# A change to a kernel

A Trainium2 kernel in Tile for eight cores. Each change is traced through the code before it is run; then its result is given, and at the end why.

## The inputs

From the reference program:

~~~python
D_MODEL = 1024
BATCH = 1
SEQ = 1024
DEPTH = 2
N_META = 16
BLK = 128
PAD_LEAD = BLK - N_META
D_MIX = 2 * D_MODEL
N_MIXERS = 4
D_GROUP = D_MIX // N_MIXERS
HEAD_DIM = 64
N_HG = D_GROUP // HEAD_DIM
FOX_HEADS = N_HG
MLA_HEADS = N_HG
MLA_NOPE = HEAD_DIM
MLA_ROPE = 32
MLA_V = HEAD_DIM
MLA_Q_RANK = D_MODEL // 4
MLA_KV_RANK = D_MODEL // 8
DSA_HEADS = N_HG
DSA_KV = 2
IDX_HEADS = 8
IDX_DIM = 64
TOPK_MAX = 256
SWA_HEADS = N_HG
SWA_KV = 2
WINDOW = 128
REL_BUCKETS = 32
REL_MAX_DIST = 128
ROPE_BASE = 10000.0
LN_EPS = 1e-5
RMS_EPS = 1e-6
NEG = -1e30
ALPHA = (2 * DEPTH) ** 0.25
BETA = (8 * DEPTH) ** -0.25
VALUE_COLS = ('a_v', 'c_v', 'd_v')
D_IN = sum(s for _, s in IN_COLS)
kernel_name = 'hymba_fox_mla_dsa_swa_deepnorm'
_drawn_inputs = setup_float32
def setup_float32(seed: int = 0) -> dict:
    key = jax.random.key(0)
    ks = jax.random.split(key, 16)
    f32 = jnp.float32
    col_scale = jnp.asarray(np.concatenate(
        [np.full((s,), BETA if name in VALUE_COLS else 1.0, dtype=np.float32) for name, s in IN_COLS]))
    ukv_scale = jnp.concatenate([jnp.ones((MLA_HEADS, MLA_NOPE), f32),
                                 jnp.full((MLA_HEADS, MLA_V), BETA, f32)], axis=-1).reshape(-1)
    return {
        'x': jax.random.normal(ks[0], (BATCH, SEQ, D_MODEL), f32),
        'meta_tokens': jax.random.normal(ks[1], (N_META, D_MODEL), f32),
        'ln0_g': 1.0 + 0.02 * jax.random.normal(ks[2], (D_MODEL,), f32),
        'ln0_b': 0.02 * jax.random.normal(ks[3], (D_MODEL,), f32),
        'rel_bias': 0.5 * jax.random.normal(ks[4], (REL_BUCKETS, DSA_HEADS + SWA_HEADS), f32),
        'w_in': jax.random.normal(ks[5], (DEPTH, D_MODEL, D_IN), f32) * D_MODEL ** -0.5 * col_scale,
        'b_f': 1.0 + 0.1 * jax.random.normal(ks[6], (DEPTH, FOX_HEADS), f32),
        'mla_gq': 1.0 + 0.02 * jax.random.normal(ks[7], (DEPTH, MLA_Q_RANK), f32),
        'mla_gkv': 1.0 + 0.02 * jax.random.normal(ks[8], (DEPTH, MLA_KV_RANK), f32),
        'w_uq': jax.random.normal(ks[9], (DEPTH, MLA_Q_RANK, MLA_HEADS * (MLA_NOPE + MLA_ROPE)), f32) * MLA_Q_RANK ** -0.5,
        'w_ukv': jax.random.normal(ks[10], (DEPTH, MLA_KV_RANK, MLA_HEADS * (MLA_NOPE + MLA_V)), f32) * MLA_KV_RANK ** -0.5 * ukv_scale,
        'sinks': 0.5 * jax.random.normal(ks[11], (DEPTH, SWA_HEADS), f32),
        'w_out': jax.random.normal(ks[12], (DEPTH, D_MIX, D_MODEL), f32) * D_MIX ** -0.5 * BETA,
        'ln_g': 1.0 + 0.02 * jax.random.normal(ks[13], (DEPTH, D_MODEL), f32),
        'ln_b': 0.02 * jax.random.normal(ks[14], (DEPTH, D_MODEL), f32),
    }
def setup_float32(seed=0):
    import zlib
    import numpy as np
    out = dict(_drawn_inputs(seed))
    spreads = {}
    factors = {'meta_tokens': 8.0,
     'ln0_g': 2.778,
     'ln0_b': 2.973,
     'rel_bias': 8.0,
     'b_f': 8.0,
     'mla_gq': 8.0,
     'mla_gkv': 8.0,
     'w_uq': 6.925,
     'w_ukv': 4.798,
     'sinks': 8.0}
    for name, (base, spread) in spreads.items():
        noise = np.random.default_rng([zlib.crc32(name.encode()), seed]).standard_normal(out[name].shape)
        drawn = base * np.exp(spread * noise) if base else spread * noise
        out[name] = __import__('jax').numpy.asarray(drawn.astype(out[name].dtype))
    for name, factor in factors.items():
        out[name] = (out[name] * factor).astype(out[name].dtype)
    return out
def setup_inputs():
    return {k: jnp.asarray(v).astype(jnp.bfloat16) for k, v in setup_float32(0).items()}
~~~

## The kernel

This version passes the check below. Parts that the changes do not touch are left out, as marked.

~~~python
import math
from contextlib import ExitStack
import numpy as np
import ml_dtypes
import concourse.bass as bass
import concourse.tile as tile
from concourse import mybir
from concourse.kernels.custom_comms.mesh import tile_mesh_allgather_device, tile_mesh_alltoall_device
F32 = mybir.dt.float32
F16 = mybir.dt.float16
BF = mybir.dt.bfloat16
ALU = mybir.AluOpType
ACT = mybir.ActivationFunctionType
AX = mybir.AxisListType.X
GROUPS = [list(range(8))]
NB = 8
TOKS = 130
# ... lines 18 to 72 left out
def kernel(tc: tile.TileContext, ins: dict, outs: list) -> None:
# ... lines 74 to 77 left out
    hank = nc.dram_tensor("hankel_rows", [2, 384], F16)
    with ctx:
        cp = ctx.enter_context(tc.tile_pool(name="const", bufs=1))
        wp = ctx.enter_context(tc.tile_pool(name="weights", bufs=1))
        ap_ = ctx.enter_context(tc.tile_pool(name="acts", bufs=1))
        kp = ctx.enter_context(tc.tile_pool(name="work", bufs=1))
# ... lines 84 to 89 stand in the diff
        for e in list(live):
            for _ in range(e[1]):
                try:
                    next(e[0])
                except StopIteration:
                    live.remove(e)
                    break
def run(g):
    for _ in g:
        pass
def _body(tc, nc, pid, ins, outs, tabs, hank, cp, wp, apool, kp, sp, ps):
    V, S, G, T, Q = nc.vector, nc.scalar, nc.gpsimd, nc.tensor, nc.sync
    def bank(tag):
        return ps.tile([128, 512], F32, name=tag, tag=tag, bufs={"sm": 3, "p1": 2, "p2": 3}[tag])
    def sm():
        return bank("sm")
    def ctile(name, shape, dt):
        return cp.tile(shape, dt, name=name, tag=name)
    x_sb = kp.tile([128, 1024], BF, name="x_sb", tag="rl", bufs=2)
    xm_sb = kp.tile([2, 1024], BF, name="xm_sb", tag="rl", bufs=2)
    Q.dma_start(out=x_sb[:], in_=ins["x"][0, :, :])
    Q.dma_start(out=xm_sb[:], in_=ins["meta_tokens"][:, :])
    S.preload_act_table_set("natural_log_exp_and_others")
    def inv_sqrt(dst, src, t):
        S.activation(dst, src, ACT.Ln)
        S.activation(dst, dst, ACT.Exp, scale=-0.5)
        V.scalar_tensor_tensor(t, src, -0.5, dst, op0=ALU.mult, op1=ALU.mult)
        V.tensor_tensor(t, t, dst, op=ALU.mult)
        V.scalar_tensor_tensor(dst, t, 1.5, dst, op0=ALU.add, op1=ALU.mult)
    C = {}
    def load_const(k, dt):
        shp = list(tabs[k].shape)
        tag = {"ohcd": "of", "dmask": "rec"}.get(k)
        C[k] = kp.tile(shp, dt, name="c_" + k, tag=tag, bufs=2 if tag == "rec" else 1) if tag else ctile("c_" + k, shp, dt)
        Q.dma_start(out=C[k][:], in_=tabs[k][:, :])
    def wtile(name, shape, dt=BF):
        return wp.tile(shape, dt, name=name, tag=name)
# ... lines 127 to 131 left out
        Q.dma_start(out=WL[:], in_=w3[:, :, O_BCQ : O_BCQ + 416])
        Q.dma_start(out=WI[:], in_=w3[:, :, O_CIQ : O_CIQ + 584])
# ... lines 134 to 137 left out
    rows = {}
# ... lines 139 to 141 left out
        S.dma_start(out=vraw[r0 : r0 + n, :], in_=src)
        rows[key] = r0
# ... lines 144 to 151 left out
    H = apool.tile([128, 8, TOKS], F32, name="H", tag="H")
    xh = apool.tile([128, 8, TOKS], F16, name="xh", tag="xh")
    xl = apool.tile([128, 8, TOKS], F16, name="xl", tag="xl")
    def split(hi, lo, src):
        S.copy(hi, src)
        V.tensor_tensor(lo, src, hi, op=ALU.subtract)
    rope_own = ctile("rope_own", [32, 2, TOKS], F32)
    for h in range(2):
        Q.dma_start(out=rope_own[:, h, 0:128], in_=tabs["rope"][32 * h : 32 * h + 32, bass.ds(pid * 128, 128)])
        Q.dma_start(out=rope_own[:, h, 128:130], in_=tabs["rope"][32 * h : 32 * h + 32, bass.ds(pid * 2 + 1024, 2)])
    for k, dt in [("eye16", F16), ("eyeb", BF), ("flip16", F16), ("causT", BF), ("utri", F32), ("iota8", F32)]:
        load_const(k, dt)
    ones32 = ctile("ones32", [128, 128], F32)
# ... lines 165 to 167 left out
    def vcol(key, c=0):
# ... lines 169 to 172 left out
    for src, dst, n in ((x_sb, xn, 128), (xm_sb, xnm, 2)):
# ... lines 174 to 200 left out
    E = dict(locals())
    def setup2():
        idxm = ctile("idxm", [128, 1040], F32)
        Q.dma_start(out=idxm[:, 0:1024], in_=tabs["idxm"][:, bass.ds(1024 - pid * 128, 1024)])
        Q.dma_start(out=idxm[:, 1024:1040], in_=tabs["idxmeta"][:, :])
# ... lines 206 to 208 left out
        Q.dma_start(out=relb[:, 0:1], in_=ins["rel_bias"][:, bass.ds(pid, 1)])
        Q.dma_start(out=relb[:, 1:2], in_=ins["rel_bias"][:, bass.ds(pid + 8, 1)])
        sraw = ctile("sraw", [1, 4], BF)
        Q.dma_start(out=sraw[:, 0:2], in_=ins["sinks"][:, :].rearrange("l o -> o l"))
        Q.dma_start(out=sraw[:, 2:4], in_=ins["b_f"][:, :].rearrange("l o -> o l"))
        QK = {}
        for nm in ("Qa", "Ka", "Qc", "Kc", "Qd", "Kd", "QB1", "QB2", "KB1", "KB2", "QB31", "KB31", "KBP1"):
# ... lines 216 to 226 left out
        for nm in ("VB", "VBl"):
# ... lines 228 to 234 left out
        E.update(idxm=idxm, QK=QK, c256=c256, sinkv=sinkv)
# ... lines 236 to 243 left out
        Q.dma_start(out=hank[:, :].rearrange("(o a) b -> o a b", o=1), in_=hrow[:])
# ... lines 245 to 258 left out
        p0 = sm()
        T.matmul(p0[:, 0:4], lhsT=ones32[0:1, :], rhs=sraw32[:], start=True, stop=True)
        V.tensor_copy(sbc[:], p0[:, 0:4])
        E.update(HK=HK, HM=HM, HMM=HMM, sbc=sbc)
        yield
    E["setup2"] = setup2()
    for l in range(2):
        with tc.manual_schedule(engines={mybir.EngineType.PE, mybir.EngineType.DVE, mybir.EngineType.Activation}):
            _layer(tc, nc, pid, ins, outs, l, E, W)
# ... lines 268 to 279 stand in the diff
        tile_mesh_allgather_device(tc, dst, src, "R p f -> S p R f", replica_groups=GROUPS, stream=stream)
    XA = apool.tile([128, 8, 8, TOKS], F16, name="XA", tag="XA")
    gather(XA[:].rearrange("p r c t -> p r (c t)"), xh[:].rearrange("p c t -> p (c t)"), "x")
    WX = wtile("WX", [128, 8, 128])
# ... lines 284 to 287 left out
    def load_mid(l_):
        w = ins["w_in"][l_, :, :].rearrange("(k p) n -> p k n", p=128)
        WH = wtile("WH", [128, 8, 6 * 64])
        WV = wtile("WV", [128, 8, 193])
        grp = (pid // 4) * 64
        Q.dma_start(out=WH[:, :, 0:64], in_=w[:, :, bass.ds(pid * 64 + O_AQ, 64)])
        Q.dma_start(out=WH[:, :, 64:128], in_=w[:, :, bass.ds(pid * 64 + O_AK, 64)])
        Q.dma_start(out=WV[:, :, 0:64], in_=w[:, :, bass.ds(pid * 64 + O_AV, 64)])
        Q.dma_start(out=WV[:, :, 64:128], in_=w[:, :, bass.ds(grp + O_CV, 64)])
        Q.dma_start(out=WV[:, :, 128:192], in_=w[:, :, bass.ds(grp + O_DV, 64)])
        Q.dma_start(out=WV[:, :, 192:193], in_=w[:, :, bass.ds(pid + O_AF, 1)])
        Q.dma_start(out=WH[:, :, 256:320], in_=w[:, :, bass.ds(pid * 64 + O_DQ, 64)])
        Q.dma_start(out=WH[:, :, 320:384], in_=w[:, :, bass.ds(grp + O_DK, 64)])
        Q.dma_start(out=WH[:, :, 128:192], in_=w[:, :, bass.ds(pid * 64 + O_CQ, 64)])
        Q.dma_start(out=WH[:, :, 192:256], in_=w[:, :, bass.ds(grp + O_CK, 64)])
        UQ = wtile("UQ", [128, 2, 128])
        Q.dma_start(out=UQ[:, :, 0:96], in_=ins["w_uq"][l_, :, :].rearrange("(k p) n -> p k n", p=128))
        UKV = wtile("UKV", [128, 192])
        Q.dma_start(out=UKV[:, 64:192], in_=ins["w_ukv"][l_, :, :])
        return {"WH": WH, "WV": WV, "UQ": UQ, "UKV": UKV}
# ... lines 308 to 310 left out
        for i, (o1, o2) in enumerate(((O_AG, O_BG), (O_CG, O_DG))):
# ... lines 312 to 324 left out
    def own(lhs, M, lo=True, tag="sm"):
# ... lines 326 to 345 left out
    for g in range(4):
        p = own(lambda k: WI[:, k, 128 * g : 128 + 128 * g], 128, first, "p2")
        for hh in range(2):
            h = 2 * g + hh
            src = p[64 * hh : 64 * hh + 64, 0:128]
# ... lines 351 to 353 left out
    for i in range(16):
        T.matmul(p[:, 0:8], lhsT=(xh if i < 8 else xl)[:, i % 8, 0:128], rhs=WI[:, i % 8, 576:584], start=(i == 0), stop=(i == 15))
    iw = sp.tile([128, 8], F32, name="iw", tag="iw")
    V.tensor_copy(iw[:], p[:, 0:8])
    PLB = kp.tile([128, 6, TOKS], F16, name="PLB", tag="PL")
    PAB = apool.tile([128, 8, 6, TOKS], F16, name="PAB", tag="PA")
    def latents():
        raws = []
        for c in range(3):
            p = own(lambda k: WL[:, k, 128 * c : 128 * c + 128], 128)
            raw = kp.tile([128, TOKS], F32, name="raw", tag="raw", bufs=3)
# ... lines 365 to 377 stand in the diff
            nt = kp.tile([128, TOKS], F32, name="nt", tag="sq", bufs=2)
            inv_sqrt(rstd[:], ms[:], nt[:])
            for c in chunks:
                nr = kp.tile([128, TOKS], F32, name="nr", tag="nr", bufs=2)
# ... lines 382 to 390 stand in the diff
    if not first:
        for nm, r in (("Qa", 96), ("Qd", 64), ("Qc", 64)):
            G.memset(QK[nm][r : r + 2, :], 0.0)
    WG = []
    def setup():
        if first:
            next(E["setup2"])
            yield
    def fullcols(A, c, j):
        if j < 2:
            return A[:, 4 * j : 4 * j + 4, c, 0:128]
# ... lines 402 to 405 left out
    def scoring():
        for h in range(8):
            rl = kp.tile([128, 1040], F32, name="rl", tag="rl", bufs=2)
            for j in range(3):
                n = 512 if j < 2 else 16
                o = bank("p2")
                T.matmul(o[:, 0:n], lhsT=IQ[:, h, :], rhs=fullcols(PAI, 0, j), start=True, stop=not first)
                if first:
                    T.matmul(o[:, 0:n], lhsT=IQ[0:64, h, :], rhs=fullcols(PAI[0:64], 1, j), start=False, stop=True)
                S.activation(rl[:, dcols(j)], o[:, 0:n], ACT.Relu)
            V.scalar_tensor_tensor(sc[:], rl[:], iw[:, h : h + 1], (idxm if h == 0 else sc)[:], op0=ALU.mult, op1=ALU.add)
            yield
    Qt, Kt = {}, {}
    for nm in "acd":
# ... lines 420 to 422 left out
    def proj(nm):
        i = "acd".index(nm)
        for j in range(3):
            p = bank("sm")
            n = 512 if j < 2 else 16
            for k in range(8):
                T.matmul(p[:, 0:n], lhsT=WH[:, k, 128 * i : 128 * i + 128], rhs=fullcols(XA, k, j), start=(k == 0), stop=(k == 7))
            S.mul(Qt[nm][0:64, dcols(j)], p[0:64, 0:n], 0.125)
            S.copy(Kt[nm][0:64, dcols(j)], p[64:128, 0:n])
            yield
# ... lines 433 to 439 left out
    def projv():
        V.memset(fl[:], 0.0)
        V.tensor_copy(XM[:].rearrange("p c (r t) -> p r c t", t=2), XA[:, :, :, 128:130])
        for b0 in range(0, 9, 2):
            p = bank("sm")
            nb = min(2, 9 - b0)
            M = 128 if b0 < 8 else 16
            for u in range(nb):
                for k in range(8):
                    T.matmul(p[0:M, 193 * u : 193 * u + 193], lhsT=tokblk(XA, k, b0 + u), rhs=WV[:, k, :], start=(k == 0), stop=(k == 7))
            pv = p[0:M, 0 : 193 * nb].rearrange("p (u v) -> p u v", u=nb)
            for t in range(3):
                S.copy(VX[0:M, b0 : b0 + nb, t, 0:64], pv[:, :, 64 * t : 64 * t + 64])
# ... lines 453 to 474 stand in the diff
                T.matmul(p[0:2, 128 * b : 128 * b + 128], lhsT=pair[:, 4 * j + b, :], rhs=eye16[:], start=True, stop=True)
            (S.copy if j else V.tensor_copy)(dst[row : row + 2, 512 * j : 512 * j + 512], p[0:2, :])
        if meta:
# ... lines 478 to 483 stand in the diff
        V.scalar_tensor_tensor(ab[:], fl[:], -1.0, fl[:], op0=ALU.mult, op1=ALU.max)
        S.activation(ab[:], ab[:], ACT.Exp, scale=-1.0)
        S.activation(ab[:], ab[:], ACT.Ln, bias=1.0)
        lf = sp.tile([128, 9], F32, name="lf", tag="lf", bufs=1)
# ... lines 488 to 497 stand in the diff
        V.tensor_tensor_scan(inc[:], ones32[:, 0:9], tot[:], 0.0, op0=ALU.mult, op1=ALU.add)
# ... lines 499 to 509 stand in the diff
            n = 512 if j < 2 else 16
            d = dcols(j)
            p = sm()
            for i in range(4):
                T.matmul(p[:, 0:n], lhsT=UQ[:, i // 2, :], rhs=fullcols(PAB, i, j), start=(i == 0), stop=(i == 3))
            S.copy(QB1[0:64, d], p[0:64, 0:n])
            G.tensor_copy(QB2[0:64, d], QB1[0:64, d])
            V.tensor_tensor(QB1[64:128, d], p[0:64, 0:n], QB1[0:64, d], op=ALU.subtract)
            r1 = kp.tile([64, 512], F32, name="r1", tag="rec", bufs=2)
            r2 = kp.tile([64, 512], F32, name="r2", tag="of")
            V.tensor_tensor(r1[0:32, 0:n], p[64:96, 0:n], C["rope"][0:32, d], op=ALU.mult)
# ... lines 521 to 546 left out
        for b0, nb in ((0, 4), (4, 4), (8, 1)):
            p = sm()
            M = 128 if b0 < 8 else 16
            for u in range(nb):
                for i in range(2):
                    T.matmul(p[0:M, 64 * u : 64 * u + 64], lhsT=tokblk(PAB, 4 + i, b0 + u), rhs=UKV[:, 128:192], start=(i == 0), stop=(i == 1))
            pv = p[0:M, 0 : 64 * nb].rearrange("p (u v) -> p u v", u=nb)
            S.copy(VB[0:M, b0 : b0 + nb, 0:64], pv)
            if first:
                V.tensor_tensor(VBl[0:M, b0 : b0 + nb, 0:64], pv, VB[0:M, b0 : b0 + nb, 0:64], op=ALU.subtract)
            yield
    MA = []
    def topk():
        bs = sp.tile([128, 16], F32, name="bs", tag="bs", bufs=1)
        mx8 = sp.tile([128, 8], F32, name="mx8", tag="mx8")
# ... lines 562 to 567 stand in the diff
        V.scalar_tensor_tensor(bs[:, 3:4], bs[:, 1:2], -0.0005, bs[:, 0:1], op0=ALU.mult, op1=ALU.add)
        V.reciprocal(bs[:, 6:7], bs[:, 2:3])
        V.tensor_scalar(bs[:, 7:8], bs[:, 2:3], 0.5**NB1, None, op0=ALU.mult)
        V.tensor_scalar(bs[:, 8:9], bs[:, 6:7], 2.0**NB1, None, op0=ALU.mult)
# ... lines 572 to 577 stand in the diff
            V.tensor_scalar(ge[:], y[:], mid[:], None, op0=ALU.is_ge, op1=ALU.add, accum_out=cnt[:, 0:1])
            V.tensor_scalar(cnt[:, 1:2], cnt[:, 0:1], 255.5, 0.5, op0=ALU.is_ge, op1=ALU.subtract)
            nm_ = sp.tile([128, 1], F32, name="mid", tag="mid")
            V.scalar_tensor_tensor(nm_[:], cnt[:, 1:2], step, mid[:], op0=ALU.mult, op1=ALU.add)
            return nm_
        mid = sp.tile([128, 1], F32, name="mid", tag="mid")
# ... lines 584 to 590 stand in the diff
        mid = sp.tile([128, 1], F32, name="mid", tag="mid")
# ... lines 592 to 598 stand in the diff
        for t, sg in ((lo_, -w2), (hi_, w2)):
            V.tensor_scalar(t[:], mid[:], sg, None, op0=ALU.add)
            V.tensor_scalar(t[:], t[:], bs[:, 7:8], bs[:, 9:10], op0=ALU.mult, op1=ALU.add)
# ... lines 602 to 607 stand in the diff
        oh = sp.tile([128, 8], F32, name="oh", tag="oh")
        V.tensor_scalar(oh[:], C["iota8"][:], cnt[:, 1:2], None, op0=ALU.is_equal)
        V.tensor_scalar(oh[:], oh[:], 3.0 * BIG, -3.0 * BIG, op0=ALU.mult, op1=ALU.add)
        V.tensor_tensor(oh[:], oh[:], mx8[:], op=ALU.add)
        V.reduce_max(bs[:, 4:5], oh[:], AX)
        V.tensor_tensor(lo_[:], lo_[:], bs[:, 4:5], op=ALU.max)
# ... lines 614 to 624 stand in the diff
        if True:
# ... lines 626 to 632 stand in the diff
                        T.matmul(
                            p[:, TOKS * (r - r0) : TOKS * (r - r0 + 1)], lhsT=WG[hf][:, k, r].rearrange("p b d -> p (b d)"),
                            rhs=(xh if i < 8 else xl)[:, k, :], start=(i == 0), stop=(i == n - 1),
                        )
                    yield
                th = kp.tile([128, 3 * TOKS], F32, name="th", tag="th")
                V.tensor_scalar(th[:, 0:w], p[:, 0:w], -80.0, None, op0=ALU.max)
                S.activation(th[:, 0:w], th[:, 0:w], ACT.Exp, scale=-1.0)
# ... lines 641 to 646 stand in the diff
    def alloc_ot():
        t = apool.tile([128, 6, 8, TOKS], F16, name="OTX", tag="PA")
        OTX.append(t)
        o1 = t[:, 0:ns].rearrange("p s r t -> p (s r t)").rearrange("p (r s t) -> p r s t", r=8, s=ns)
        m1 = t[:, 2 : 2 + ns].rearrange("p s r t -> p (s r t)").rearrange("p (r s t) -> p r s t", r=8, s=ns)
        o2, m2 = t[:, 4:5].rearrange("p s r t -> p r s t"), t[:, 5:6].rearrange("p s r t -> p r s t")
        if first:
            G.memset(o1[0:64, :, 1, :], 0.0)
        else:
            G.memset(o1[:, :, :, 128:130], 0.0)
            G.memset(o2[:, :, :, 128:130], 0.0)
        return o1, m1, o2, m2
    P3 = [(KB3, QB3)] if first else []
    AT = {
        "a": dict(p1=[(Kt["a"], Qt["a"])], p2=[(Kt["a"], Qt["a"])], m=Qt["a"], row=96, vs=[Vt["a"]], prow=0, lo=None),
        "d": dict(p1=[(Kt["d"], Qt["d"])], p2=[(Kt["d"], Qt["d"])], m=Qt["d"], row=64, vs=[Vt["d"]], prow=64, lo=None),
        "b": dict(p1=[(KBP, QB2)], p2=[(KB1, QB1), (KB2, QB2)] + P3, m=QB2, row=96, vs=[VB, VBl] if first else [VB], prow=64, lo=1 if first else None),
        "c": dict(p1=[(Kt["c"], Qt["c"])], p2=[(Kt["c"], Qt["c"])], m=Qt["c"], row=64, vs=[Vt["c"]], prow=0, lo=None),
    }
    hbs = {"c": 0, "d": 1}
    def emit(p, base, ops):
        for n, (c0, c1, lt, rt) in enumerate(ops):
            T.matmul(p[:, c0 - base : c1 - base], lhsT=lt, rhs=rt, start=(n == 0), stop=(n == len(ops) - 1))
    def p1(nm):
        A = AT[nm]
        hb = hbs.get(nm)
        mt2 = sp.tile([128, 3, 9], F32, name="mt2", tag="mt2")
        V.memset(mt2[:], -BIG)
        V.memset(mt2[:, 0, 8:9], 0.0)
        pm = sm()
        nmeta = 1 if nm == "d" else 8
        for i in range(nmeta):
            ops = [(qt[:, 128 * i : 128 * i + 128], kt[:, 1024:1040]) for (kt, qt) in A["p1"]]
            if nm == "c":
                ops.append((eyeb[:], MA[0][:, i, 1024:1040]))
            if hb is not None and i == 0:
                ops.append((E["HM"][hb][:], flipm))
            for n, (lt, rt) in enumerate(ops):
                T.matmul(pm[:, 16 * i : 16 * i + 16], lhsT=lt, rhs=rt, start=(n == 0), stop=(n == len(ops) - 1))
        if first:
            ops = [(qt[:, 1024:1040], kt[:, 1024:1040]) for (kt, qt) in A["p1"]]
# ... lines 688 to 717 left out
        else:
            for i in range(8):
                for bk in range(2):
                    a, b = 512 * bk, min(128 * (i + 1), 512 * bk + 512)
                    if a >= b:
                        continue
                    pr = bank("p1")
                    ops = [(a, b, qt[:, 128 * i : 128 * i + 128], kt[:, a:b]) for (kt, qt) in A["p1"]]
                    if nm == "c":
                        ops.append((a, b, eyeb[:], MA[0][:, i, a:b]))
                        for j in (i - 1, i):
                            if j >= 0 and a <= 128 * j < b:
                                ops.append((128 * j, 128 * j + 128, E["HK"][0][:, 128 * (i - j) : 128 * (i - j) + 128], flip[:]))
                    elif a <= 128 * i < b:
                        ops.append((128 * i, 128 * i + 128, causT[:], eyeb[:]))
                    emit(pr, a, ops)
                    V.reduce_max(mt2[:, bk, i : i + 1], pr[:, 0 : b - a], AX)
                    yield
        mt = sp.tile([128, 9], F32, name="mt", tag="mt")
        V.tensor_reduce(mt[:], mt2[:].rearrange("p k i -> p i k"), AX, ALU.max)
        if nm == "d":
# ... lines 739 to 746 stand in the diff
        hb = hbs.get(nm)
        PT = kp.tile([128, 4608], F16, name="PT", tag="PT", bufs=2)
        PM = kp.tile([16, 1040], F16, name="PM", tag="PM", bufs=2)
        offs = {}
        PTs[nm] = (PT, PM, offs)
        o = 0
        if nm == "d":
            kt, qt = A["p2"][0]
            for g in range(4):
                pr = bank("p2")
# ... lines 757 to 793 left out
        for bk in range(2):
# ... lines 795 to 802 left out
            if hb is not None and bk == 0:
                ops.append((0, 128, flipm, E["HM"][hb][:]))
            emit(pr[0:16], a, ops)
            S.activation(PM[0:16, a:b], pr[0:16, 0 : b - a], ACT.Exp)
            yield
        if first:
            pr = bank("p2")
            ops = [(0, 16, kt[:, 1024:1040], qt[:, 1024:1040]) for (kt, qt) in A["p2"]]
            if nm != "d":
                ops.append((0, 16, eyeb[0:16, 0:16], causT[0:16, 0:16]))
            if hb is not None:
# ... lines 814 to 820 stand in the diff
        mq1 = 128 if nm == "d" else 1024
        if nm == "d":
            es = kp.tile([1, 1040], F16, name="es", tag="MHa")
            for j in range(3 if first else 2):
                d = dcols(j)
                n = d.stop - d.start
# ... lines 827 to 836 stand in the diff
            for v in A["vs"]:
                if ch == 2:
                    ops.append((0, 16, v[0:16, 8, :], PM[0:16, 1024:1040]))
                    continue
                for j in range(8):
                    o, q0, q1 = offs[j]
                    a, b = max(q0, d.start), min(q1, d.stop)
                    if a < b:
                        ops.append((a - d.start, b - d.start, v[:, j, :], PT[:, o + a - q0 : o + b - q0]))
                a, b = max(0, d.start), min(mq1, d.stop)
                if a < b:
                    ops.append((a - d.start, b - d.start, v[0:16, 8, :], PM[0:16, a:b]))
            for i, (a, b, lt, rt) in enumerate(ops):
                T.matmul(pv[:, a:b], lhsT=lt, rhs=rt, start=(i == 0), stop=(i == len(ops) - 1))
                if i % 3 == 2:
                    yield
            rec = kp.tile([64, 512], F32, name="rec", tag="rec", bufs=2)
# ... lines 854 to 860 stand in the diff
            r = 4 if ch < 2 else 8
            vw = lambda t: t.rearrange("p (r t) -> p r t", r=r)
            if A["lo"] is None:
                V.tensor_tensor(dest(0, A["prow"]), vw(pv[0:64, 0:n]), vw(rec[:, 0:n]), op=ALU.mult)
            else:
                of = kp.tile([64, 512], F32, name="of", tag="of")
# ... lines 867 to 885 stand in the diff
        for i in range(2):
            i4 = 2 * hf + i
            Q.dma_start(
                out=t[64 * i : 64 * i + 64, :, :],
# ... lines 890 to 921 stand in the diff
            V.tensor_tensor(mf[:], mf[:], SG[0][:], op=ALU.mult)
# ... lines 923 to 933 stand in the diff
        for oh in range(2):
            for i in range(8):
                T.matmul(P[oh][:], lhsT=MHa[:, i, 0:128], rhs=WO[0][:, i, 512 * oh : 512 * oh + 512], start=(i == 0), stop=False)
            for c in range(4):
                for xs in (MLa, xsl):
                    T.matmul(P[oh][:, 128 * c : 128 * c + 128], lhsT=xs[:, 4 * oh + c, 0:128], rhs=eye16[:], start=False, stop=False)
        V.tensor_tensor(MHc[:], MX2[:, :, 0, :], SG[1][:], op=ALU.mult)
        st = sp.tile([128, 2, 6], F32, name="st", tag="st")
# ... lines 942 to 968 left out
        for o0, o1 in RG:
# ... lines 970 to 984 left out
    for src in (Z, z2):
# ... lines 986 to 1007 left out
                V.tensor_scalar(H[:, o, :], Z[:, o, :], vcol(("ln_g", l), o), vcol(("ln_b", l), o), op0=ALU.mult, op1=ALU.add)
        split(xh[:, hs, :], xl[:, hs, :], H[:, hs, :])
~~~

## The check

Each version is built for the chip and then run in the instruction-level simulator with its race detector on. The run must end, and the outputs must be finite and agree with the reference within bounds. A version can fail by a data race, a semaphore race, a deadlock, NaN or inf, wrong values, a read of memory that it has not written, or a refusal by the build. The simulator fills memory that was never written with NaN and refuses most reads of bytes that still belong to an earlier tile. Tile gives a tile its slot at its first write; tiles of one tag take their slots in the order in which the code first writes them, while other ready work may be reordered; a deadlock over slots is found when the kernel is built.

## Change 1, to the kernel above

~~~diff
--- before.py
+++ after.py
@@ -84,6 +84,118 @@
         sp = ctx.enter_context(tc.tile_pool(name="small", bufs=2))
         ps = ctx.enter_context(tc.psum_pool(name="pss", bufs=1))
         _body(tc, nc, pid, ins, outs, tabs, hank, cp, wp, ap_, kp, sp, ps)
+class Meter:
+    def __init__(self, plan, eng, real):
+        self.plan, self.eng, self.real = plan, eng, real
+    def __getattr__(self, name):
+        f = getattr(self.real, name)
+        def call(*a, **k):
+            aps = [x for x in list(a) + list(k.values()) if hasattr(x, "shape") and hasattr(x, "dtype")]
+            n = max([int(np.prod(x.shape[1:])) for x in aps] + [1])
+            if self.eng == "PE":
+                n = int(np.prod(aps[0].shape[1:]))
+                wide = any(x.dtype == F32 for x in aps[1:])
+                cost = max(n * 0.51, 60.0) * (4.0 if wide else 1.0)
+            elif self.eng == "DVE":
+                fast = len(aps) and all(x.dtype != F32 for x in aps[:2])
+                cost = 60.0 + n / (1.5 if fast else 0.96)
+            elif self.eng == "ACT":
+                cost = 105.0 + n / 1.4
+            else:
+                cost = 100.0 + n * (2.7 if name == "tensor_tensor" else 0.9)
+            if not name.startswith("dma"):
+                self.plan.instr(self.eng, cost)
+            return f(*a, **k)
+        return call
+class Thread:
+    def __init__(self, gen, prio, ready=0.0, eng="PE"):
+        self.gen, self.prio, self.eng = gen, prio, eng
+        self.soft = self.hard = ready
+        self.ready = ready
+        self.event = None
+        self.tag = None
+class Plan:
+    def __init__(self):
+        self.E = {"PE": 0.0, "DVE": 0.0, "ACT": 0.0, "POOL": 0.0}
+        self.slots = {"sm": [0.0] * 3, "p1": [0.0] * 2, "p2": [0.0] * 3}
+        self.events = {}
+        self.cur = None
+        self.t0 = 0.0
+        self.prev = 0.0
+        self.held = []
+        self.live = []
+    def instr(self, eng, cost):
+        if self.cur is None:
+            return
+        start = max(self.E[eng], self.t0)
+        if eng != "PE":
+            start = max(start, self.prev + 100.0)
+        end = start + cost
+        self.E[eng] = end
+        if eng == "PE":
+            self.pe_end = end
+        self.prev = max(self.prev, end) if eng == "PE" else end
+        self.last = max(self.last, end)
+    def bank(self, tag, hold):
+        if self.cur is None:
+            return
+        s = self.slots[tag]
+        i = min(range(len(s)), key=lambda j: s[j])
+        self.t0 = max(self.t0, min(s[i], 1e9))
+        self.cur.tag = tag
+        if hold:
+            s[i] = 1e12
+            self.cur.hold = (tag, i)
+        else:
+            self.held.append((tag, i))
+            s[i] = 1e11
+    def release(self):
+        if self.cur is not None:
+            self.held.append(self.cur.hold)
+    def set(self, name):
+        self.events[name] = self.last
+    def start_of(self, th):
+        t = max(th.ready, self.E[th.eng])
+        if th.eng == "PE" and th.tag is not None:
+            t = max(t, min(self.slots[th.tag]))
+        return t
+    def run(self, threads):
+        live = list(threads)
+        while live:
+            opts = []
+            for th in live:
+                if th.event is not None:
+                    if th.event not in self.events:
+                        continue
+                    th.ready = max(th.ready, self.events[th.event])
+                    th.event = None
+                opts.append((self.start_of(th), th))
+            assert opts, [t.event for t in live]
+            m = min(o[0] for o in opts)
+            th = min((o for o in opts if o[0] <= m + 250.0), key=lambda o: o[1].prio)[1]
+            self.cur = th
+            self.t0 = self.prev = th.ready
+            self.last = th.ready
+            self.pe_end = th.ready
+            self.held = []
+            try:
+                r = next(th.gen)
+            except StopIteration:
+                r = "end"
+            for tag, i in self.held:
+                self.slots[tag][i] = self.last + 100.0
+            th.hard = max(th.hard, self.last)
+            if r is None:
+                th.ready = self.pe_end
+            elif r == "hard":
+                th.ready = th.hard + 150.0
+            elif isinstance(r, float):
+                th.ready = th.hard + r * 1000.0
+            elif isinstance(r, tuple):
+                th.event = r[1]
+            if r == "end":
+                live.remove(th)
+        self.cur = None
 def weave(*gens):
     live = [[g, n] for g, n in gens]
     while live:
@@ -268,12 +380,28 @@
         if l == 0:
             W = E["W_next"]
 def _layer(tc, nc, pid, ins, outs, l, E, W):
-    V, S, G, T, Q = nc.vector, nc.scalar, nc.gpsimd, nc.tensor, nc.sync
+    plan = Plan()
+    V, S, G, T = (Meter(plan, n, e) for n, e in (("DVE", nc.vector), ("ACT", nc.scalar), ("POOL", nc.gpsimd), ("PE", nc.tensor)))
+    Q = nc.sync
     cp, wp, apool, kp, sp, ps = (E[k] for k in ("cp", "wp", "apool", "kp", "sp", "ps"))
-    bank, sm, split, vcol, C, wtile = (E[k] for k in ("bank", "sm", "split", "vcol", "C", "wtile"))
+    vcol, C, wtile = (E[k] for k in ("vcol", "C", "wtile"))
+    def bank(tag, hold=False):
+        plan.bank(tag, hold)
+        return E["bank"](tag)
+    def sm():
+        return bank("sm")
+    def split(hi, lo, src):
+        S.copy(hi, src)
+        V.tensor_tensor(lo, src, hi, op=ALU.subtract)
+    def inv_sqrt(dst, src, t):
+        S.activation(dst, src, ACT.Ln)
+        S.activation(dst, dst, ACT.Exp, scale=-0.5)
+        V.scalar_tensor_tensor(t, src, -0.5, dst, op0=ALU.mult, op1=ALU.mult)
+        V.tensor_tensor(t, t, dst, op=ALU.mult)
+        V.scalar_tensor_tensor(dst, t, 1.5, dst, op0=ALU.add, op1=ALU.mult)
     eye16, eyeb, flip, causT = (C[k] for k in ("eye16", "eyeb", "flip16", "causT"))
     flipm = flip[0:16, 112:128]
-    H, xh, xl, ones32, inv_sqrt, rope_own = (E[k] for k in ("H", "xh", "xl", "ones32", "inv_sqrt", "rope_own"))
+    H, xh, xl, ones32, rope_own = (E[k] for k in ("H", "xh", "xl", "ones32", "rope_own"))
     first = l == 0
     w3, WL, WI = W["w3"], W["WL"], W["WI"]
     def gather(dst, src, stream):
@@ -365,13 +493,17 @@
             S.copy(raw[:], p[:, 0:TOKS])
             raws.append(raw)
             yield
+        yield "hard"
         for chunks, dim, scl, gk, base in (((0, 1), 256.0, 96.0, "gq", 0), ((2,), 128.0, 1.0, "gkv", 4)):
-            pss = bank("p1")
+            sqs = []
             for c in chunks:
                 sq = kp.tile([128, TOKS], F32, name="sq", tag="sq", bufs=2)
                 V.tensor_tensor(sq[:], raws[c][:], raws[c][:], op=ALU.mult)
+                sqs.append(sq)
+            yield "hard"
+            pss = bank("p1")
+            for c, sq in zip(chunks, sqs):
                 T.matmul(pss[:, 0:TOKS], lhsT=ones32[:], rhs=sq[:], start=(c == chunks[0]), stop=(c == chunks[-1]))
-            yield
             ms = kp.tile([128, TOKS], F32, name="ms", tag="ms", bufs=2)
             V.tensor_scalar(ms[:], pss[:, 0:TOKS], scl / dim, scl * 1e-6, op0=ALU.mult, op1=ALU.add)
             rstd = kp.tile([128, TOKS], F32, name="rstd", tag="rstd", bufs=2)
@@ -382,9 +514,10 @@
                 V.scalar_tensor_tensor(nr[:], raws[c][:], vcol((gk, l), c - chunks[0]), rstd[:], op0=ALU.mult, op1=ALU.mult)
                 s0 = base + 2 * (c - chunks[0])
                 split(PLB[:, s0, :], PLB[:, s0 + 1, :], nr[:])
+            yield
         gather(PAB[:].rearrange("p r c t -> p r (c t)"), PLB[:].rearrange("p c t -> p (c t)"), "b")
         WG.extend(load_wg(l))
-        yield
+        yield 9.0
     G.tensor_scalar(UQ[:, :, 96:112], UQ[:, :, 80:96], -1.0, None, op0=ALU.mult)
     G.tensor_copy(UQ[:, :, 112:128], UQ[:, :, 64:80])
     G.tensor_copy(UKV[:, 0:64], UKV[:, 64:128])
@@ -453,22 +586,11 @@
             f0 = (b0 + 1) % 9
             V.tensor_copy(fl[0:M, f0 : f0 + nb].unsqueeze(2), pv[:, :, 192:193])
             yield
-    def rows_dma(cols, dst, row, meta):
-        pair = sp.tile([128, 2, 9], F16, name="pair2", tag="pair2")
-        V.tensor_copy(pair[:, 0, :], cols)
-        V.tensor_tensor(pair[:, 1, :], cols, pair[:, 0, :], op=ALU.subtract)
-        p = sm()
-        T.matmul(p[0:18, 0:128], lhsT=pair[:].rearrange("p a b -> p (a b)"), rhs=eye16[:], start=True, stop=True)
-        rt = kp.tile([18, 128], F16, name="rt", tag="rt", bufs=2)
-        V.tensor_copy(rt[:], p[0:18, 0:128])
-        for h in range(2):
-            S.dma_start(out=dst[row + h : row + h + 1, 0:1024], in_=rt[9 * h : 9 * h + 8, :])
-            if meta:
-                S.dma_start(out=dst[row + h : row + h + 1, 1024:1040], in_=rt[9 * h + 8 : 9 * h + 9, 0:16])
-    def rows_from_cols(cols, dst, row, meta):
+    def rows(cols, dst, row, meta):
         pair = sp.tile([128, 9, 2], F16, name="pair", tag="pair")
         V.tensor_copy(pair[:, :, 0:1], cols.unsqueeze(2))
         V.tensor_tensor(pair[:, :, 1:2], cols.unsqueeze(2), pair[:, :, 0:1], op=ALU.subtract)
+        yield "hard"
         for j in range(2):
             p = sm()
             for b in range(4):
@@ -478,6 +600,7 @@
             p = sm()
             T.matmul(p[0:2, 0:16], lhsT=pair[0:16, 8, :], rhs=eye16[0:16, 0:16], start=True, stop=True)
             S.copy(dst[row : row + 2, 1024:1040], p[0:2, 0:16])
+        yield "hard"
     def fox():
         V.tensor_scalar(fl[:], fl[:], E["sbc"][:, 2 + l : 3 + l], None, op0=ALU.add)
         ab = sp.tile([128, 9], F32, name="ab", tag="ab", bufs=1)
@@ -488,10 +611,11 @@
         V.memset(lf[:], 0.0)
         V.scalar_tensor_tensor(lf[:, 1:9], fl[:, 1:9], 0.0, ab[:, 1:9], op0=ALU.min, op1=ALU.subtract)
         V.scalar_tensor_tensor(lf[0:16, 0:1], fl[0:16, 0:1], 0.0, ab[0:16, 0:1], op0=ALU.min, op1=ALU.subtract)
-        pcs = bank("p1")
+        yield "hard"
+        pcs = bank("p1", hold=True)
         T.matmul(pcs[:, 0:9], lhsT=C["utri"][:], rhs=lf[:], start=True, stop=True)
         T.matmul(pcs[:, 16:25], lhsT=ones32[:], rhs=lf[:], start=True, stop=True)
-        yield
+        yield "hard"
         tot = sp.tile([128, 9], F32, name="tot", tag="tot", bufs=1)
         V.tensor_copy(tot[:], pcs[:, 16:25])
         inc = sp.tile([128, 9], F32, name="inc", tag="inc", bufs=1)
@@ -499,11 +623,11 @@
         ncs = sp.tile([128, 9], F32, name="ncs", tag="ncs", bufs=1)
         V.tensor_tensor(ncs[:], tot[:], inc[:], op=ALU.subtract)
         V.tensor_tensor(ncs[:], ncs[:], pcs[:, 0:9], op=ALU.subtract)
+        plan.release()
         ncs2 = sp.tile([128, 9], F32, name="ncs2", tag="ncs2", bufs=1)
         V.tensor_copy(ncs2[:, 0:8], ncs[:, 1:9])
         V.tensor_copy(ncs2[:, 8:9], ncs[:, 0:1])
-        rows_dma(ncs2[:], Kt["a"], 64, True)
-        yield
+        yield from rows(ncs2[:], Kt["a"], 64, True)
     QB1, QB2, KB1, KB2, VB, VBl, QB3, KB3, KBP = (QK[k] for k in ("QB1", "QB2", "KB1", "KB2", "VB", "VBl", "QB31", "KB31", "KBP1"))
     def projb():
         for j in range(3):
@@ -562,6 +686,7 @@
         V.max(mx8[:], sc[:])
         tmp = kp.tile([128, 1040], F32, name="tmp", tag="tmp")
         V.scalar_tensor_tensor(tmp[:], idxm[:], -2.0, sc[:], op0=ALU.mult, op1=ALU.add)
+        yield "hard"
         V.tensor_reduce(bs[:, 0:1], tmp[:], AX, ALU.min)
         V.tensor_tensor(bs[:, 1:2], mx8[:, 0:1], bs[:, 0:1], op=ALU.subtract)
         V.tensor_scalar(bs[:, 2:3], bs[:, 1:2], 1.001, 1e-20, op0=ALU.mult, op1=ALU.add)
@@ -572,6 +697,7 @@
         y = kp.tile([128, 1040], F16, name="y", tag="IQ")
         ge = kp.tile([128, 1040], F16, name="ge", tag="ge")
         V.tensor_scalar(tmp[:], sc[:], bs[:, 3:4], bs[:, 3:4], op0=ALU.max, op1=ALU.subtract)
+        yield "hard"
         V.tensor_scalar(y[:], tmp[:], bs[:, 6:7], None, op0=ALU.mult)
         def count(mid, step):
             cnt = sp.tile([128, 2], F32, name="cnt", tag="cnt")
@@ -584,7 +710,7 @@
         V.memset(mid[:], 0.5)
         for it in range(NB1):
             mid = count(mid, 0.5 ** (it + 1))
-            yield
+            yield "hard"
         V.tensor_scalar(bs[:, 10:11], mid[:], bs[:, 2:3], None, op0=ALU.mult)
         V.tensor_tensor(bs[:, 9:10], bs[:, 10:11], bs[:, 3:4], op=ALU.add)
         V.tensor_scalar(y[:], tmp[:], bs[:, 10:11], bs[:, 8:9], op0=ALU.subtract, op1=ALU.mult)
@@ -592,7 +718,7 @@
         V.memset(mid[:], 0.0)
         for it in range(NB2):
             mid = count(mid, ZR * 0.5 ** (it + 1))
-            yield
+            yield "hard"
         w2 = ZR * 0.5 ** (NB2 + 1) + 0.0006
         lo_ = sp.tile([128, 1], F32, name="lo_", tag="lo_")
         hi_ = sp.tile([128, 1], F32, name="hi_", tag="hi_")
@@ -602,6 +728,7 @@
         cnt = sp.tile([128, 2], F32, name="cnt", tag="cnt")
         gb = kp.tile([128, 1040], BF, name="gb", tag="IQ")
         V.tensor_scalar(gb[:], sc[:], hi_[:], None, op0=ALU.is_ge, op1=ALU.add, accum_out=cnt[:, 0:1])
+        yield "hard"
         V.scalar_tensor_tensor(tmp[:], gb[:], -2.0 * BIG, sc[:], op0=ALU.mult, op1=ALU.add)
         V.max(mx8[:], tmp[:])
         V.tensor_scalar(cnt[:, 1:2], cnt[:, 0:1], -1.0, 255.0, op0=ALU.mult, op1=ALU.add)
@@ -614,11 +741,14 @@
         V.tensor_scalar(bs[:, 5:6], cnt[:, 1:2], 0.0, -BIG, op0=ALU.is_ge, op1=ALU.mult)
         V.tensor_tensor(bs[:, 5:6], bs[:, 5:6], hi_[:], op=ALU.add)
         V.tensor_tensor(lo_[:], lo_[:], bs[:, 5:6], op=ALU.max)
-        msk = kp.tile([128, 1040], BF, name="msk", tag="PL")
+        yield "hard"
+        msk = kp.tile([128, 1040], BF, name="msk", tag="ge")
         V.tensor_scalar(msk[:], sc[:], lo_[:], -BIG, op0=ALU.is_lt, op1=ALU.mult)
+        yield ("ev", "projected")
         MA.append(apool.tile([128, 8, 1040], BF, name="MA", tag="XA"))
         gather(MA[0][:], msk[:], "m")
-        yield
+        plan.set("masked")
+        yield 9.0
     SG = [kp.tile([128, 8, TOKS], F32, name="SG0", tag="SG0"), kp.tile([128, 8, TOKS], F16, name="SG1", tag="SG1")]
     RG = ((0, 3), (3, 6), (6, 8))
     def gates(hf):
@@ -626,7 +756,7 @@
             n = 16 if hf == 0 and first else 8
             for r0, r1 in RG:
                 w = (r1 - r0) * TOKS
-                p = bank("sm")
+                p = bank("sm", hold=True)
                 for r in range(r0, r1):
                     for i in range(n):
                         k = i % 8
@@ -641,6 +771,7 @@
                 S.activation(th[:, 0:w], th[:, 0:w], ACT.Ln, bias=1.0)
                 S.activation(th[:, 0:w], th[:, 0:w], ACT.Exp, scale=-1.0)
                 V.tensor_tensor(SG[hf][:, r0:r1, :], th[:, 0:w].rearrange("p (r t) -> p r t", t=TOKS), p[:, 0:w].rearrange("p (r t) -> p r t", t=TOKS), op=ALU.mult)
+                plan.release()
                 yield
     ns = 2 if first else 1
     OTX = []
@@ -739,8 +870,7 @@
             V.tensor_scalar(mt[:], mt[:], E["sbc"][:, l : l + 1], -1.0 / MS, op0=ALU.max, op1=ALU.mult)
         else:
             V.tensor_scalar(mt[:], mt[:], -1.0 / MS, None, op0=ALU.mult)
-        (rows_from_cols if nm == "c" else rows_dma)(mt[:], A["m"], A["row"], first)
-        yield
+        yield from rows(mt[:], A["m"], A["row"], first)
     PTs = {}
     def p2(nm):
         A = AT[nm]
@@ -814,7 +944,7 @@
                 ops.append((0, 16, flipm, E["HMM"][hb][:]))
             emit(pr[0:16], 0, ops)
             S.activation(PM[0:16, 1024:1040], pr[0:16, 0:16], ACT.Exp)
-        yield
+        yield "hard"
     def av(nm):
         A = AT[nm]
         PT, PM, offs = PTs[nm]
@@ -827,10 +957,11 @@
                 pe = sm()
                 T.matmul(pe[0:1, 0:n], lhsT=c256[A["row"] : A["row"] + 2, :], rhs=A["m"][A["row"] : A["row"] + 2, d], start=True, stop=True)
                 S.activation(es[:, d], pe[0:1, 0:n], ACT.Exp, bias=E["sbc"][0:1, l : l + 1])
+            yield "hard"
         for ch in range(3 if first else 2):
             d = dcols(ch)
             n = d.stop - d.start
-            pv = sm()
+            pv = bank("sm", hold=True)
             ops = []
             if nm == "d":
                 ops.append((0, n, sinkv[0:1, :], es[:, d]))
@@ -854,7 +985,7 @@
             S.activation(rec[:, 0:n], pv[64:128, 0:n], ACT.Ln)
             S.activation(rec[:, 0:n], rec[:, 0:n], ACT.Exp, scale=-1.0)
             def dest(sl, pr0):
-                OT = OT1 if nm in "ab" else OT2
+                OT = X["OT"][0 if nm in "ab" else 2]
                 if ch < 2:
                     return OT[pr0 : pr0 + 64, 4 * ch : 4 * ch + 4, sl, 0:128]
                 return OT[pr0 : pr0 + 64, :, sl, 128:130]
@@ -867,19 +998,11 @@
                 V.tensor_tensor(of[:, 0:n], pv[0:64, 0:n], rec[:, 0:n], op=ALU.mult)
                 S.copy(dest(0, A["prow"]), vw(of[:, 0:n]))
                 V.tensor_tensor(dest(A["lo"], A["prow"]), vw(of[:, 0:n]), dest(0, A["prow"]), op=ALU.subtract)
+            plan.release()
             yield
     def chain(*gs):
         for g in gs:
             yield from g
-    weave((scoring(), 1), (latents(), 1))
-    bg = chain(proj("a"), projv(), proj("d"), proj("c"), setup(), fox())
-    weave((topk(), 1), (bg, 2))
-    if not first:
-        gB = kp.tile([128, 1024], BF, name="gB", tag="rl", bufs=2)
-        bB = kp.tile([128, 1024], BF, name="bB", tag="rl", bufs=2)
-        Q.dma_start(out=gB[:], in_=ins["ln_g"][1, :].unsqueeze(0).broadcast_to([128, 1024]))
-        Q.dma_start(out=bB[:], in_=ins["ln_b"][1, :].unsqueeze(0).broadcast_to([128, 1024]))
-    weave((p1("a"), 2), (projb(), 1), (gates(0), 2))
     WO = []
     def load_wo(hf):
         t = wp.tile([128, 8, 1024], BF, name="WO", tag="wbig", bufs=2)
@@ -890,32 +1013,47 @@
                 in_=ins["w_out"][l, 512 * i4 : 512 * i4 + 512, :].rearrange("(r p) n -> p r n", p=64),
             )
         WO.append(t)
-    load_wo(0)
-    if first:
-        E["W_next"] = load_mid(1)
-    OT1, MX1, OT2, MX2 = alloc_ot()
-    def send1():
+    X = {}
+    def do(f):
+        f()
+        return
+        yield
+    def wait(name):
+        yield ("ev", name)
+    def mark(name):
+        plan.set(name)
+        return
+        yield
+    def after_projb():
+        X["OT"] = alloc_ot()
+        if first:
+            E["W_next"] = load_mid(1)
+        plan.set("ot")
+        return
+        yield
+    def send(i, stream):
+        o, m = X["OT"][2 * i], X["OT"][2 * i + 1]
         tile_mesh_alltoall_device(
-            tc, MX1.rearrange("p r s t -> p r (s t)"), OT1.rearrange("p r s t -> p r (s t)"), replica_groups=GROUPS, stream="o1"
+            tc, m.rearrange("p r s t -> p r (s t)"), o.rearrange("p r s t -> p r (s t)"), replica_groups=GROUPS, stream=stream
         )
+        yield 6.0
+    GB = {}
+    def residual():
+        if not first:
+            GB["g"] = kp.tile([128, 1024], BF, name="gB", tag="rl", bufs=2)
+            GB["b"] = kp.tile([128, 1024], BF, name="bB", tag="rl", bufs=2)
+            Q.dma_start(out=GB["g"][:], in_=ins["ln_g"][1, :].unsqueeze(0).broadcast_to([128, 1024]))
+            Q.dma_start(out=GB["b"][:], in_=ins["ln_b"][1, :].unsqueeze(0).broadcast_to([128, 1024]))
+            GB["xsl"] = kp.tile([128, 8, TOKS], F16, name="xsl", tag="ge")
+            GB["MLa"] = MLa = kp.tile([128, 8, TOKS], F16, name="MLa", tag="MLa")
+            S.mul(MLa[:], H[:], math.sqrt(2.0))
+            V.scalar_tensor_tensor(GB["xsl"][:], H[:], math.sqrt(2.0), MLa[:], op0=ALU.mult, op1=ALU.subtract)
         yield
-    weave((p1("d"), 1), (p2("a"), 2))
-    weave((p1("b"), 2), (p2("d"), 1), (av("a"), 1))
-    weave((p2("b"), 2), (av("d"), 1))
-    weave((p1("c"), 1), (chain(av("b"), send1()), 1), (gates(1), 1))
-    load_wo(1)
-    run(p2("c"))
-    MHa = kp.tile([128, 8, TOKS], F16, name="MHa", tag="MHa")
-    MLa = kp.tile([128, 8, TOKS], F16, name="MLa", tag="MLa")
-    if not first:
-        xsl = kp.tile([128, 8, TOKS], F16, name="xsl", tag="ge")
-        S.mul(MLa[:], H[:], math.sqrt(2.0))
-        V.scalar_tensor_tensor(xsl[:], H[:], math.sqrt(2.0), MLa[:], op0=ALU.mult, op1=ALU.subtract)
     def mix1():
-        yield
-        yield
-        yield
-        yield
+        MX1 = X["OT"][1]
+        GB["MHa"] = MHa = kp.tile([128, 8, TOKS], F16, name="MHa", tag="MHa")
+        if first:
+            GB["MLa"] = MLa = kp.tile([128, 8, TOKS], F16, name="MLa", tag="MLa")
         if first:
             mf = kp.tile([128, 8, TOKS], F32, name="mf", tag="tmp")
             V.tensor_tensor(mf[:], MX1[:, :, 0, :], MX1[:, :, 1, :], op=ALU.add)
@@ -923,11 +1061,19 @@
             split(MHa[:], MLa[:], mf[:])
         else:
             V.tensor_tensor(MHa[:], MX1[:, :, 0, :], SG[0][:], op=ALU.mult)
-        yield
-    weave((av("c"), 1), (mix1(), 1))
-    tile_mesh_alltoall_device(
-        tc, MX2.rearrange("p r s t -> p r (s t)"), OT2.rearrange("p r s t -> p r (s t)"), replica_groups=GROUPS, stream="o2"
-    )
+        yield "hard"
+    threads = [
+        Thread(chain(scoring(), mark("scored"), topk(), p1("c"), p2("c"), wait("ot"), av("c"), send(1, "o2")), 2, 2000.0),
+        Thread(chain(latents(), wait("projv"), projb(), after_projb(), p1("b"), p2("b"), av("b"), send(0, "o1"), wait("g0"), wait("d_done"), mix1()), 3, 0.0),
+        Thread(chain(proj("a"), projv(), mark("projv"), setup(), fox(), p1("a"), p2("a"), wait("ot"), av("a")), 4, 3000.0),
+        Thread(chain(wait("projv"), proj("d"), proj("c"), mark("projected"), p1("d"), p2("d"), wait("ot"), av("d"), mark("d_done")), 5, 3000.0),
+        Thread(chain(gates(0), mark("g0"), do(lambda: load_wo(0)), gates(1), do(lambda: load_wo(1)), wait("masked"), residual()), 6, 35000.0),
+    ]
+    plan.run(threads)
+    OT1, MX1, OT2, MX2 = X["OT"]
+    MHa, MLa = GB["MHa"], GB["MLa"]
+    if not first:
+        gB, bB, xsl = GB["g"], GB["b"], GB["xsl"]
     MHc = kp.tile([128, 8, TOKS], F16, name="MHc", tag="IQ")
     if not first:
         P = [bank("p1"), bank("p1")]
~~~

### Trace

1. The diff, in order.
 - `Meter`, `Thread`, `Plan`: Python that runs at build time. It models engine times and the banks `sm` 3, `p1` 2, `p2` 3, and picks which generator emits next.
 - `_layer` head: engines wrapped by `Meter`; local `bank`, `sm`, `split`, `inv_sqrt`.
 - `latents`: both squares before `pss`; tags `sq`, `p1`.
 - `rows_dma` removed; `rows` (PE to PSUM to copy) serves all; tags `pair`, `sm`.
 - `fox`: `pcs` held in `p1`; rows through `rows`.
 - `topk`: "hard" yields, `msk` moved from tag `PL` to `ge`, event before `MA` (tag `XA`).
 - `gates`, `av`: `sm` bank held over yields.
 - `p1`, `p2`: yields; `rows` at the end of `p1`.
 - Tail: the ordered weaves become five threads under `plan.run`; `OTX`, `MHa`, `MLa`, `xsl`, `gB`, `bB` created inside threads.

2. `Meter`. Does a wrapped call change its operands? `return f(*a, **k)` passes them through. For a matmul `aps[0]` is the output, given positionally; keyword-only `dma_start` skips `instr`. With `self.cur` None, `instr` and `bank` return early, which covers the code outside `run`. This closes.

3. `rows`. Are the operands legal and indices right? `pair` is [128, 9, 2] F16 and `lhsT=pair[:, 4 * j + b, :]` is K=128, M=2, so PSUM rows 0:2 and columns 128*b. j=0 covers blocks 0..3, j=1 blocks 4..7, and the meta block is column 8 on partitions 0:16. `ncs2[:, 8:9]` is the meta column, so the order matches. Destinations start at partition 64 or 96. VectorE and ScalarE may read PSUM, as the Trainium skill's PSUM page says. This closes.

4. `latents`. For chunks (0, 1) two `sq` tiles fill `bufs=2`; both are read by the two matmuls into `pss`; then `nt` of the same tag is written after those matmuls in code order. `ms`, `rstd`, `nr` stay within one step. This closes.

5. `msk` in `ge`. `ge` is last written in the final `count`; `msk` comes later in the same generator. `xsl` (tag `ge`) follows `wait("masked")`, set after the gather. `MA` in tag `XA` follows `projected`, and thread 4 waits for `projv` first, so all printed `XA` readers are emitted. This closes.

6. `es` and `MHa` share tag `MHa`. `mix1` comes after `wait("d_done")`, set after `av("d")`. This closes. `mf` in tag `tmp` is not tied to `topk`, which last reads `tmp` at `V.max(mx8[:], tmp[:])`; `wait("g0")` is behind a start at 35000 ns and gate matmuls at the lowest priority. That order rests on the model only, so it stays a smaller risk.

7. `load_mid(1)` runs in `after_projb`, and thread 4 may still have `proj("c")` to emit from the old `WH`. The new `WH` is written by DMA on `Q`, which is outside the manual engines (`PE`, `DVE`, `Activation`). The DMA waits for the old readers; those printed matmuls do not wait for it. This closes.

8. What ordered the attentions before? `p1("a")` with `projb`; `p1("d")` with `p2("a")`; `p1("b")` with `p2("d")` and `av("a")`; `p2("b")` with `av("d")`; then `p1("c")`, and `p2("c")` alone after `av("b")`. So one `p1` at a time, and at most two `PT` tiles live. The new threads 2, 3 and 4 carry b, a and d, with these printed waits: `projv` for b and d, `ot` before `av("a")` and `av("d")`. No wait orders one `p1` or `p2` against another.

9. `mt2`: `sp` has `bufs=2`. `V.memset(mt2[:], -BIG)` opens it and `V.tensor_reduce(mt[:], mt2[:]...)` closes it, with many yields between. Can three `p1` generators be open? Thread 3 enters after `fox`, thread 4 after `proj("c")`, thread 2 after `projb`; on entry each has last tag `sm`, so `start_of` does not look at `p1` slots. Inside, all compete for two `p1` banks: equal `min(slots["p1"])`, so the lowest `prio` wins, 3 before 4 before 5. A thread already inside is starved, keeping its `mt2`.
 If a and d are inside when b enters, b's memset is the third `mt2`. DVE is in manual order; the memset waits for a release whose `reduce_max` and `tensor_reduce` stand later on DVE. That is a cycle.

10. How likely is that overlap on layer 0? `topk` is DVE work at priority 2: each `count` models 1040 F16 elements at about 750 ns plus small operations, tens of microseconds over `NB1 + NB2`. `p1` needs about 590 ns of DVE per 512 columns, so `p1("a")` is stretched. `projb` starts after the latents' gather (modelled 9 µs) and `projv`; `fox` and `proj("c")` start from the same `projv`. The three entries lie close together. The exact times depend on lines left out.

11. `PT`: `bufs=2`, opened in `p2`, last read by PE in `av`. `Plan.slots` has no entry for it. Could three be open? `p2("a")` and `p2("d")` may finish and wait at `("ev", "ot")`, each holding one. After `ot`, thread 2 has priority 3 over 4 and 5 for `p1("b")` and `p2("b")`. If `p2("b")` comes before `av("a")` or `av("d")` is emitted to its end, the `Exp` on ACT waits for a slot; PE runs until its three `p2` banks are full, and `av("a")` stands behind that on PE and its `Ln` behind it on ACT. That is again a cycle. `PM` has the same lifetime and count.

12. `sm` holds: `av` of a, b, d, c and `gates` each hold one over yields, five possible holders for 3 slots. Does `Plan.bank` refuse a fourth? `self.t0 = max(self.t0, min(s[i], 1e9))` only moves a clock and the tile is made anyway. A thread coming from `p2` has `tag` "p2" and passes `start_of`. With three held, a fourth bank's first matmul on PE precedes the remaining matmuls of the holders: a third way into the same cycle. Step 11's case leads straight into this one.

13. Is every send complete? `send(0, "o1")` reads `OT1`, which holds a (partitions 0:64) and b (64:128). It follows only `av("b")`; no `a_done` exists, and a has the lower priority. `send(1, "o2")` after `av("c")` has no wait on d either; c is late behind the mask, so d is probably done. For a the order rests on the model. If b ends first, unwritten bytes are sent, a read fault that only the simulator would meet.

14. Weighing. Operands, the new `rows` and the tags guarded by events hold. What is unguarded: `mt2` with two slots for three concurrent `p1`, `PT`/`PM` with two for three concurrent `p2`..`av`, and `sm` with three for five holders, all on engines kept in emission order. None is certain without the left-out costs, but each has one cause, and a slot cycle is found at the build, before the possible unwritten send of step 13. The forecast is a deadlock over slots at build.

Verdict before the run: it deadlocks (chance of passing: 27 in 100).

### Result

The version deadlocked.

~~~text
concourse.bass_interp.DeadlockException: Deadlock detected!
Tile WO_1417 (needed by I-1418, InstDMACopy from kernel.py::1011) is waiting for a slot of tag 'wbig' of pool 'weights' (bufs=2); all of that tag's slots are held by WG_725, WG_743.
Tile XA_2538 (needed by I-2540, InstRemoteDMABroadcastHostgenTriggerAnt from custom_comms/mesh.py::135) is waiting for a slot of tag 'XA' (without tag= or offset=, a tile's tag is its name) of pool 'acts' (bufs=1); all of that tag's slots are held by MA_1573.
Tile mt2_1226 (needed by I-1227, InstMemset from kernel.py::108) is waiting for a slot of tag 'mt2' (without tag= or offset=, a tile's tag is its name) of pool 'small' (bufs=2); all of that tag's slots are held by mt2_1146, mt2_1170.
Tile p1_1268 (needed by I-1269, InstMatmult from kernel.py::108) is waiting for a slot of tag 'p1' (without tag= or offset=, a tile's tag is its name) of pool 'pss' (bufs=2); all of that tag's slots are held by p1_1236, p1_1249.
If the tiles on a line above must be live at the same time, raise bufs= for their tag or give some of them another tag.
Core 0, ins I-1228, InstMemset from kernel.py::108 deadlocked waiting for instruction I-1227, InstMemset from kernel.py::108 to complete in instruction I-1228
Core 0, ins I-1234, InstTensorReduce from kernel.py::108 deadlocked waiting for instruction I-1227, InstMemset from kernel.py::108 to complete in instruction I-1234
Core 0, ins I-1243, InstTensorReduce from kernel.py::108 deadlocked 
~~~

## Trying a fix

Step 9 found it: mt2_1226 waits while mt2_1146 and mt2_1170, two open p1 generators, hold both bufs; I-1234 and p1_1268 stall behind I-1227. This repair bounds open tiles at emission, and also covers steps 11 to 13, mf in tmp, and projb's "of" before setup().

~~~diff
--- before.py
+++ after.py
@@ -114,4 +114,5 @@
         self.ready = ready
         self.event = None
+        self.want = None
         self.tag = None
 class Plan:
@@ -125,4 +126,5 @@
         self.held = []
         self.live = []
+        self.free = {"row": 1, "pt": 2, "sm": 2}
     def instr(self, eng, cost):
         if self.cur is None:
@@ -165,4 +167,6 @@
             opts = []
             for th in live:
+                if th.want is not None and self.free[th.want] == 0:
+                    continue
                 if th.event is not None:
                     if th.event not in self.events:
@@ -174,4 +178,7 @@
             m = min(o[0] for o in opts)
             th = min((o for o in opts if o[0] <= m + 250.0), key=lambda o: o[1].prio)[1]
+            if th.want is not None:
+                self.free[th.want] -= 1
+                th.want = None
             self.cur = th
             self.t0 = self.prev = th.ready
@@ -192,4 +199,6 @@
             elif isinstance(r, float):
                 th.ready = th.hard + r * 1000.0
+            elif isinstance(r, tuple) and r[0] == "take":
+                th.want = r[1]
             elif isinstance(r, tuple):
                 th.event = r[1]
@@ -757,4 +766,5 @@
             for r0, r1 in RG:
                 w = (r1 - r0) * TOKS
+                yield ("take", "sm")
                 p = bank("sm", hold=True)
                 for r in range(r0, r1):
@@ -773,4 +783,5 @@
                 V.tensor_tensor(SG[hf][:, r0:r1, :], th[:, 0:w].rearrange("p (r t) -> p r t", t=TOKS), p[:, 0:w].rearrange("p (r t) -> p r t", t=TOKS), op=ALU.mult)
                 plan.release()
+                plan.free["sm"] += 1
                 yield
     ns = 2 if first else 1
@@ -962,4 +973,5 @@
             d = dcols(ch)
             n = d.stop - d.start
+            yield ("take", "sm")
             pv = bank("sm", hold=True)
             ops = []
@@ -1000,4 +1012,5 @@
                 V.tensor_tensor(dest(A["lo"], A["prow"]), vw(of[:, 0:n]), dest(0, A["prow"]), op=ALU.subtract)
             plan.release()
+            plan.free["sm"] += 1
             yield
     def chain(*gs):
@@ -1015,4 +1028,8 @@
         WO.append(t)
     X = {}
+    def guard(name, *gs):
+        yield ("take", name)
+        yield from chain(*gs)
+        plan.free[name] += 1
     def do(f):
         f()
@@ -1064,8 +1081,8 @@
         yield "hard"
     threads = [
-        Thread(chain(scoring(), mark("scored"), topk(), p1("c"), p2("c"), wait("ot"), av("c"), send(1, "o2")), 2, 2000.0),
-        Thread(chain(latents(), wait("projv"), projb(), after_projb(), p1("b"), p2("b"), av("b"), send(0, "o1"), wait("g0"), wait("d_done"), mix1()), 3, 0.0),
-        Thread(chain(proj("a"), projv(), mark("projv"), setup(), fox(), p1("a"), p2("a"), wait("ot"), av("a")), 4, 3000.0),
-        Thread(chain(wait("projv"), proj("d"), proj("c"), mark("projected"), p1("d"), p2("d"), wait("ot"), av("d"), mark("d_done")), 5, 3000.0),
+        Thread(chain(scoring(), mark("scored"), topk(), guard("row", p1("c")), guard("pt", p2("c"), wait("ot"), av("c")), wait("d_done"), send(1, "o2")), 2, 2000.0),
+        Thread(chain(latents(), wait("projv"), projb(), after_projb(), guard("row", p1("b")), guard("pt", p2("b"), av("b")), wait("a_done"), send(0, "o1"), wait("g0"), wait("d_done"), wait("masked"), mix1()), 3, 0.0),
+        Thread(chain(proj("a"), projv(), setup(), mark("projv"), guard("row", fox()), guard("row", p1("a")), guard("pt", p2("a"), wait("ot"), av("a")), mark("a_done")), 4, 3000.0),
+        Thread(chain(wait("projv"), proj("d"), proj("c"), mark("projected"), guard("row", p1("d")), guard("pt", p2("d"), wait("ot"), av("d")), mark("d_done")), 5, 3000.0),
         Thread(chain(gates(0), mark("g0"), do(lambda: load_wo(0)), gates(1), do(lambda: load_wo(1)), wait("masked"), residual()), 6, 35000.0),
     ]
~~~

One p1 or fox at a time bounds mt2 and pair; two PT/PM holders and two sm holders leave every later allocation a slot whose last use is already emitted. No holder waits for a thread that needs its own permit: "ot" needs none. Space is unchanged. The risk is a tile left open over a yield in unprinted lines of p1, p2 or projb, or a fault in layer 1 or in the values that the deadlock hid. Chance of passing: 72 in 100.

The patched version passed the check.

The run confirms that the build finds no slot cycle and that the values hold; no chip ran it. The patch cures the fault but adds order: `"row": 1` lets one `p1` or `fox` be open, where `mt2` and `pair` have two slots, so their overlap is lost. No hunk was tested alone; moving `setup()` first guesses at left-out readers of `ohcd`. `Plan.bank` can still push its modelled clock to `1e9`.

## Why change 1 failed

A tile held across yields keeps its slot until its last use is done, and that use may be emitted after another generator's first write to the same tag. On an engine kept in emission order by `tc.manual_schedule`, a first write that must wait for a read standing behind it can never start. Before the change, the fixed weaves had at most one `p1` open at a time, which protected `mt2`; nothing in `Plan` counts its slots.

On a chip. The build stops while the instructions are being ordered, so no program exists and nothing reaches a chip.

The trace in hindsight. The forecast was right, and step 9 decided it. Step 10 rested on left-out lines and modelled times; the message settles that the overlap occurs. Steps 11 and 12, on `PT`/`PM` and `sm`, were not run to a failure of their own, and step 13's early `send(0, "o1")` was not met, because the build stopped first. Step 13 is wrong that only the simulator would meet that fault: on a chip the send would carry whatever the bytes of `OT1` held before `av("a")` wrote them, and the values would be wrong. The patched version guards all three, so its pass does not show which of them would have failed. The trace did not consider the slots of `pair`: its tile also lives across a yield, with two slots and up to four `rows` users at once.

To carry over. When fixed weaves become a dynamic interleaving on engines kept in emission order, list every tile that lives across a yield and compare the number of generators that can hold one at once with its tag's `bufs`.
